# A change to a kernel

A Trainium2 kernel in Tile. Each change is traced through the code before it is run; then its result is given, and at the end why.

## The inputs

From the reference program:

~~~python
D_MODEL = 1024
BATCH = 1
SEQ = 256
DEPTH = 4
N_MIXERS = 3
N_LAYERS_A = (DEPTH + 2) // 3
N_LAYERS_B = (DEPTH + 1) // 3
N_LAYERS_C = DEPTH // 3
HEAD_DIM = 64
ROT_DIM = HEAD_DIM // 4
ROPE_THETA = 500000.0
NORM_EPS = 1e-6
NEG_INF = -1e30
Q_BLOCK = 128
DIFF_HEADS = D_MODEL // (2 * HEAD_DIM)
DIFF_QK_WIDTH = DIFF_HEADS * 2 * HEAD_DIM
DIFF_V_DIM = 2 * HEAD_DIM
DIFF_SUBLN_EPS = 1e-5
MOBA_HEADS = D_MODEL // HEAD_DIM
MOBA_BLOCK = 256
MOBA_TOPK = 3
NSA_HEADS = D_MODEL // HEAD_DIM
NSA_GROUPS = NSA_HEADS // 4
NSA_REP = NSA_HEADS // NSA_GROUPS
NSA_Q_BLOCK = 64
CMP_LEN = 32
CMP_STRIDE = 16
CMP_HIDDEN = 4 * HEAD_DIM
SLC_BLOCK = 64
SLC_TOPK = 16
WINDOW = 512
FORCED_SCORE = 1e9
NSA_KV_WIDTH = NSA_GROUPS * HEAD_DIM
NSA_IN_WIDTH = NSA_HEADS * HEAD_DIM + 6 * NSA_KV_WIDTH + 3 * NSA_HEADS
D_FF = 2816
kernel_name = "hybrid_diff_moba_nsa_macaron_trunk"
_drawn_inputs = setup_inputs
def setup_inputs(seed: int = 0) -> dict:
    key = jax.random.key(seed)
    ks = jax.random.split(key, 15)
    def nrm(k, shape):
        return jax.random.normal(k, shape, jnp.float32)
    def w(k, shape, fan_in):
        return nrm(k, shape) * fan_in ** -0.5
    return {
        "x": nrm(ks[0], (BATCH, SEQ, D_MODEL)),
        "norm_g": 1.0 + 0.05 * nrm(ks[1], (DEPTH, 6, D_MODEL)),
        "ffn_w_in": w(ks[2], (DEPTH, 2, D_MODEL, 2 * D_FF), D_MODEL),
        "ffn_w_out": w(ks[3], (DEPTH, 2, D_FF, D_MODEL), D_FF),
        "diff_w_in": w(ks[4], (N_LAYERS_A, D_MODEL, 3 * DIFF_QK_WIDTH), D_MODEL),
        "diff_w_out": w(ks[5], (N_LAYERS_A, DIFF_HEADS * DIFF_V_DIM, D_MODEL), DIFF_HEADS * DIFF_V_DIM),
        "diff_lambda": 0.1 * nrm(ks[6], (N_LAYERS_A, 4, HEAD_DIM)),
        "diff_subln": 1.0 + 0.05 * nrm(ks[7], (N_LAYERS_A, DIFF_V_DIM)),
        "moba_w_in": w(ks[8], (N_LAYERS_B, D_MODEL, 3 * MOBA_HEADS * HEAD_DIM), D_MODEL),
        "moba_w_out": w(ks[9], (N_LAYERS_B, MOBA_HEADS * HEAD_DIM, D_MODEL), MOBA_HEADS * HEAD_DIM),
        "nsa_w_in": w(ks[10], (N_LAYERS_C, D_MODEL, NSA_IN_WIDTH), D_MODEL),
        "nsa_w_out": w(ks[11], (N_LAYERS_C, NSA_HEADS * HEAD_DIM, D_MODEL), NSA_HEADS * HEAD_DIM),
        "nsa_cmp_pe": 0.2 * nrm(ks[12], (N_LAYERS_C, 2, CMP_LEN, HEAD_DIM)),
        "nsa_cmp_w1": w(ks[13], (N_LAYERS_C, 2, CMP_LEN * HEAD_DIM, CMP_HIDDEN), CMP_LEN * HEAD_DIM),
        "nsa_cmp_w2": w(ks[14], (N_LAYERS_C, 2, CMP_HIDDEN, HEAD_DIM), CMP_HIDDEN),
    }
def setup_inputs(seed=0):
    import zlib
    import numpy as np
    out = dict(_drawn_inputs(seed))
    spreads = {}
    factors = {}
    for name, (base, spread) in spreads.items():
        noise = np.random.default_rng([zlib.crc32(name.encode()), seed]).standard_normal(out[name].shape)
        drawn = base * np.exp(spread * noise) if base else spread * noise
        out[name] = jnp.asarray(drawn.astype(out[name].dtype))
    for name, factor in factors.items():
        out[name] = (out[name] * factor).astype(out[name].dtype)
    return out
~~~

## The kernel

This version passes the check below. Parts that the changes do not touch are left out, as marked.

~~~python
import math
from contextlib import ExitStack
import numpy as np
import concourse.bass as bass
import concourse.tile as tile
from concourse import mybir
F32 = mybir.dt.float32
F32R = mybir.dt.float32r
AF = mybir.ActivationFunctionType
ALU = mybir.AluOpType
AX = mybir.AxisListType
PSUM = bass.MemoryType.PSUM
P = 128
S = 256
NT = S // P
D = 1024
KD = D // P
DEPTH = 4
DH = 64
NPAIR = D // P
D_FF = 2816
ROT = 16
# ... lines 23 to 25 left out
SCALE = DH ** -0.5
NSA_IN = 2608
CMP_LEN = 32
CMP_STRIDE = 16
NC_CMP = S // CMP_STRIDE - 1
CMP_HID = 256
NGRP = 4
# ... lines 33 to 35 left out
class Trunk:
# ... lines 37 to 40 left out
        self.raw = pool("raw", 3)
        self.wt = pool("wt", 4)
        self.xp = pool("xp", 2)
        self.work = pool("work", 1)
        self.small = pool("small", 4)
        self.mm = pool("mm", 2, space=PSUM)
        self.tp = pool("tp", 2, space=PSUM)
        self.yy = pool("yy", 4, space=PSUM)
        self.n = 0
        self.consts()
    def consts(self):
# ... lines 52 to 57 left out
        self.ident = c.tile([P, P], F32, name="ident")
        nc.gpsimd.memset(self.ident, 1.0)
        nc.gpsimd.affine_select(out=self.ident, in_=self.ident, compare_op=ALU.is_equal, fill=0.0,
                                base=0, pattern=[[-1, P]], channel_multiplier=1)
        self.negh = c.tile([P, 1], F32, name="negh")
        nc.gpsimd.memset(self.negh, -0.5)
    def attn_consts(self):
        nc, c = self.nc, self.const
        self.mask = c.tile([P, S], F32, name="mask")
# ... lines 67 to 74 stand in the diff
            nc.gpsimd.affine_select(out=self.cmask[:, t], in_=self.cmask[:, t], compare_op=ALU.is_ge, fill=NEG,
                                    base=t * P - CMP_LEN + 1, pattern=[[-CMP_STRIDE, CMP_STRIDE]],
                                    channel_multiplier=1)
        self.seen = c.tile([P, 1], F32, name="seen")
        nc.gpsimd.memset(self.seen, 1.0)
        nc.gpsimd.affine_select(out=self.seen, in_=self.seen, compare_op=ALU.is_ge, fill=0.0,
                                base=1 - CMP_LEN, pattern=[[0, 1]], channel_multiplier=1)
        self.rope_t = c.tile([P, NT, 2 * ROT], F32, name="rope_t")
        nc.sync.dma_start(self.rope_t, self.a["rope"].rearrange("(t p) c -> p t c", p=P))
    def stat(self, n=1):
        self.n += 1
        return self.small.tile([P, n], F32, tag=f"st{n}", name=f"st{self.n}", bufs=8)
    def power(self, v, n=1):
        r = self.stat(n)
# ... lines 89 to 104 stand in the diff
    def product(self, out, x, units, first=True, last=True, cols=None):
        nc = self.nc
        steps = []
        for kt, (hi, lo, nk, w) in units:
            s = slice(0, w) if cols is None else cols
            for k in range(nk):
                steps += [(x[0][:, kt + k, :], hi[:, k, s]), (x[0][:, kt + k, :], lo[:, k, s]),
                          (x[1][:, kt + k, :], hi[:, k, s])]
        for i, (l, r) in enumerate(steps):
            nc.tensor.matmul(out, l, r, start=first and i == 0, stop=last and i == len(steps) - 1)
    def hilo(self, src, hi, lo):
        self.nc.scalar.copy(hi, src)
        self.nc.vector.tensor_tensor(lo, src, hi.bitcast(F32), op=ALU.subtract)
# ... lines 118 to 122 left out
    def xprep(self, t, gpre):
        nc = self.nc
        self.n += 1
        xg = self.work.tile([P, D], F32, tag="xg", name=f"xg{self.n}")
        xh = self.xp.tile([P, KD, P], F32R, tag="xh", name=f"xh{self.n}")
        xl = self.xp.tile([P, KD, P], F32R, tag="xl", name=f"xl{self.n}")
        for b in range(2):
            s = slice(b * 512, b * 512 + 512)
            nc.vector.tensor_tensor(xg[:, s], self.h[t][:, s], gpre[:, s], op=ALU.mult)
            tp = self.tp.tile([P, 4, P], F32, tag="tp", name=f"tpx{self.n}_{b}")
# ... lines 133 to 137 left out
    def mean_square(self, parts, f):
        nc = self.nc
        v = None
        for x in parts:
            self.n += 1
            junk = self.work.tile([P, 512], F32, tag="junk", name=f"junk{self.n}")
            ssq = self.stat()
# ... lines 145 to 152 left out
    def finish(self, t, y, gpost, half):
        nc = self.nc
        self.n += 1
        yg = self.work.tile([P, D], F32, tag="yg", name=f"yg{self.n}")
        for b in range(2):
            s = slice(b * 512, b * 512 + 512)
            nc.vector.tensor_tensor(yg[:, s], y[b], gpost[:, s], op=ALU.mult)
        v = self.mean_square(y, 4.0 if half else 1.0)
        r = self.power(v)
        for b in range(2):
            s = slice(b * 512, b * 512 + 512)
# ... lines 164 to 169 stand in the diff
            f, l = first and i == 0, last and i == len(steps) - 1
            for b in range(2):
                s = slice(b * 512, b * 512 + 512)
                nc.tensor.matmul(y[b], x[0][:, kt, :], hi[:, k, s], start=f, stop=False)
                nc.tensor.matmul(y[b], x[0][:, kt, :], lo[:, k, s], start=False, stop=False)
# ... lines 175 to 186 stand in the diff
            G = {}
            def in_units(c0, w):
                if w == 512:
                    return [(0, self.unit(w_in, 0, 4, c0, w)), (4, self.unit(w_in, 512, 4, c0, w))]
                return [(0, self.unit(w_in, 0, 8, c0, w))]
            def gate_up(j):
                c0, w = chunks[j]
                ug = in_units(c0, w)
                uu = in_units(D_FF + c0, w)
                order = [(0, 0), (1, 0), (0, 1), (1, 1)] if j == 0 else [(0, 0), (0, 1), (1, 0), (1, 1)]
                sl = {}
                for which, t in order:
                    ps = self.mm.tile([P, 512], F32, tag="mm", name=f"ps{l}{f}_{j}_{which}{t}")
# ... lines 200 to 208 left out
            def turn(j, t):
                n = chunks[j][1] // P
                g = G.pop((j, t))
                tp = self.tp.tile([P, 4, P], F32, tag="tp", name=f"tpg{l}{f}_{j}_{t}")
                for k in range(n):
                    nc.tensor.transpose(tp[:, k, :], g[:, k * P:(k + 1) * P], self.ident)
                gh = pool.tile([P, 4, P], F32R, tag="gh", name=f"gh{l}{f}_{j}_{t}", bufs=4)
                gl = pool.tile([P, 4, P], F32R, tag="gl", name=f"gl{l}{f}_{j}_{t}", bufs=4)
                self.hilo(tp[:, :n], gh[:, :n], gl[:, :n])
# ... lines 218 to 224 stand in the diff
                self.out_product(t, y[t], G.pop((j, t)), units, j == 0, j == len(chunks) - 1)
            last = len(chunks) - 1
            for j in range(len(chunks)):
                gate_up(j)
                turn(j, 0)
                if j:
                    u = out_units(j - 1)
# ... lines 232 to 237 left out
                if j:
                    out(j - 1, 1, u)
                if j == last:
                    out(j, 1, u2)
                    end(1, y[1])
    def attention(self, l, X, end):
        kind, j = l % 3, l // 3
# ... lines 245 to 277 stand in the diff
        src = ps.rearrange("p (h d) -> p h d", d=DH)
        for i in range(dup):
            self.nc.scalar.activation(x[:, :, i, :], src, AF.Copy, scale=r)
        return x
    def rope(self, x, t):
        g = self.nc.gpsimd
        n, half = x.shape[1], ROT // 2
        self.n += 1
        s = self.pool.tile([P, n, ROT], F32, tag="rot", name=f"rot{self.n}")
        tab = lambda a, b: self.rope_t[:, t, None, a:b].to_broadcast([P, n, b - a])
        g.tensor_tensor(s[:, :, :half], x[:, :, half:ROT], tab(ROT, ROT + half), op=ALU.mult)
        g.tensor_tensor(s[:, :, half:], x[:, :, :half], tab(ROT + half, 2 * ROT), op=ALU.mult)
        g.tensor_tensor(x[:, :, :ROT], x[:, :, :ROT], tab(0, ROT), op=ALU.mult)
        g.tensor_tensor(x[:, :, :ROT], x[:, :, :ROT], s, op=ALU.add)
    def flip(self, x):
        self.n += 1
        tp = self.tp.tile([P, 4, P], F32, tag="tp", name=f"tpf{self.n}")
        for k in range(4):
            self.nc.tensor.transpose(tp[:, k, :], x[:, k * P:(k + 1) * P], self.ident)
        return tp
    def take_q(self, c, X):
# ... lines 299 to 306 stand in the diff
        s = slice(t * P, (t + 1) * P)
        self.nc.vector.tensor_copy(self.kT[:DH, i0:i0 + 4, 0, s], tp[:DH])
        self.nc.scalar.copy(self.kT[DH:, i0:i0 + 4, 1, s], tp[DH:])
    def take_k(self, c, X):
# ... lines 311 to 346 stand in the diff
        nc.gpsimd.memset(vz, 0.0)
        def take_v(c):
            def take(t, ps):
# ... lines 350 to 388 stand in the diff
        v = pool.tile([P, NT, D], F32, name=f"v{l}", bufs=1)
        lam = pool.tile([P, 2, 2, DH], F32, name=f"lam{l}", bufs=1)
        nc.sync.dma_start(lam, self.a["diff_lambda"][j].rearrange("(a b) d -> a b d", a=2)[None]
                          .to_broadcast([P, 2, 2, DH]))
        prod = pool.tile([P, 2, DH], F32, name=f"prod{l}", bufs=1)
        nc.vector.tensor_tensor(prod, lam[:, :, 0, :], lam[:, :, 1, :], op=ALU.mult)
        ex = self.stat(2)
        nc.vector.tensor_reduce(ex, prod, op=ALU.add, axis=AX.X)
        nc.scalar.activation(ex, ex, AF.Exp)
        nlam = pool.tile([P, 1], F32, name=f"nlam{l}", bufs=1)
        nc.vector.tensor_scalar(nlam, ex[:, 1:2], ex[:, 0:1], -init, op0=ALU.subtract, op1=ALU.add)
        gsub = pool.tile([P, 1], F32, name=f"gsub{l}", bufs=1)
# ... lines 401 to 490 stand in the diff
            nc.vector.tensor_scalar(nr, X[t][1], -1.0, None, op0=ALU.mult)
            gt = gates[:, t].rearrange("p c h -> p h c")
            nc.scalar.activation(gt, ps[:, 256:].rearrange("p (h c) -> p h c", c=3), AF.Exp, scale=nr)
            gt = gates[:, t]
            nc.vector.tensor_scalar(gt, gt, 1.0, None, op0=ALU.add)
# ... lines 496 to 503 stand in the diff
                for k in range(4):
                    i = 2 * g0 + k
                    nc.tensor.matmul(ps[:, k], self.qT[:, i, t * P:(t + 1) * P], kcb[:, i // 2],
                                     start=True, stop=True)
                e = pool.tile([P, 8, 2 * nb], F32, tag="ec", name=f"ec{self.n}")
                nc.gpsimd.memset(e, 0.0)
                s = e[:, :, :nb]
                nc.vector.tensor_tensor(s, ps[:, :, :, :nb].rearrange("p a b n -> p (a b) n"),
                                        self.cmask[:, t, None, :].to_broadcast([P, 8, nb]), op=ALU.add)
                top, tot, r = self.stat(8), self.stat(8), self.stat(8)
                nc.vector.tensor_reduce(top, s, op=ALU.max, axis=AX.X)
                nc.vector.tensor_tensor(s, s, top[:, :, None].to_broadcast([P, 8, nb]), op=ALU.subtract)
                nc.scalar.activation(s, s, AF.Exp, scale=SCALE)
                nc.vector.tensor_reduce(tot, s, op=ALU.add, axis=AX.X)
# ... lines 518 to 594 stand in the diff
        nc.scalar.copy(hk, tp[:, :2, :DH])
# ... lines 596 to 603 stand in the diff
        for k in range(2):
            nc.tensor.matmul(ps, w2[:, 0, k].rearrange("p u d -> p (u d)"), hk[:, k, :], start=k == 0, stop=k == 1)
        nc.vector.tensor_copy(kcb[:DH, :, 0, :nb], ps[:DH])
        nc.vector.tensor_copy(kcb[DH:, :, 1, :nb], ps[DH:])
        ps = self.yy.tile([P, NGRP, P], F32, tag="yy", name=f"pv{l}")
        for g in range(NGRP):
# ... lines 610 to 616 left out
    def run(self, phases):
        a = self.a
        state = {}
        def prep(i, t):
            l, kind, f = phases[i]
# ... lines 622 to 627 left out
        for i, (l, kind, f) in enumerate(phases):
            X = list(state["X"])
            k = {("ffn", 0): 1, ("attn", 0): 3, ("ffn", 1): 5}[kind, f]
            gpost = self.bcast_row(a["norm_g"][l, k], "gpost")
            def end(t, y):
                self.finish(t, y, gpost, kind == "ffn")
                if i + 1 < len(phases):
                    prep(i + 1, t)
                else:
                    self.nc.sync.dma_start(a["out"][0, t * P:(t + 1) * P, :], self.h[t])
# ... lines 638 to 642 left out
def rope_table():
    half = ROT // 2
# ... lines 645 to 668 left out
~~~

## The check

Each version is built for the chip and then run in the instruction-level simulator with its race detector on. The run must end, and the outputs must be finite and agree with the reference within bounds. A version can fail by a data race, a semaphore race, a deadlock, NaN or inf, wrong values, a read of memory that it has not written, or a refusal by the build. The simulator fills memory that was never written with NaN and refuses most reads of bytes that still belong to an earlier tile. Tile gives a tile its slot at its first write; tiles of one tag take their slots in the order in which the code first writes them, while other ready work may be reordered; a deadlock over slots is found when the kernel is built.

## Change 1, to the kernel above

~~~diff
--- before.py
+++ after.py
@@ -67,8 +67,6 @@
         nc.gpsimd.memset(self.mask, 0.0)
         nc.gpsimd.affine_select(out=self.mask, in_=self.mask, compare_op=ALU.is_ge, fill=NEG,
                                 base=P, pattern=[[-1, S]], channel_multiplier=1)
-        self.kT = c.tile([P, NPAIR, 2, S], F32, name="kT")
-        nc.gpsimd.memset(self.kT, 0.0)
         self.cmask = c.tile([P, NT, CMP_STRIDE], F32, name="cmask")
         nc.gpsimd.memset(self.cmask, 0.0)
         for t in range(NT):
@@ -89,16 +87,16 @@
         src = self.negh if n == 1 else self.negh.to_broadcast([P, n])
         self.nc.gpsimd.tensor_tensor(r, v, src, op=ALU.pow)
         return r
-    def unit(self, W, r0, nk, c0, w):
+    def unit(self, W, r0, nk, c0, w, home=None):
         nc = self.nc
         self.n += 1
         raw = self.raw.tile([P, nk, w], F32, tag="raw", name=f"raw{self.n}")
         nc.sync.dma_start(raw, W[r0:r0 + nk * P, c0:c0 + w].rearrange("(k p) n -> p k n", p=P))
-        return self.split_unit(raw, nk, w)
-    def split_unit(self, raw, nk, w):
-        nc = self.nc
-        hi = self.wt.tile([P, nk, w], F32R, tag="hi", name=f"hi{self.n}")
-        lo = self.wt.tile([P, nk, w], F32R, tag="lo", name=f"lo{self.n}")
+        return self.split_unit(raw, nk, w, home or self.wt)
+    def split_unit(self, raw, nk, w, home):
+        nc = self.nc
+        hi = home.tile([P, nk, w], F32R, tag="hi", name=f"hi{self.n}")
+        lo = home.tile([P, nk, w], F32R, tag="lo", name=f"lo{self.n}")
         nc.scalar.copy(hi, raw)
         nc.vector.tensor_tensor(lo, raw, hi.bitcast(F32), op=ALU.subtract)
         return hi, lo, nk, w
@@ -164,6 +162,9 @@
             nc.vector.scalar_tensor_tensor(self.h[t][:, s], yg[:, s], r, self.h[t][:, s],
                                            op0=ALU.mult, op1=ALU.add)
     def out_product(self, t, y, x, units, first, last):
+        for _ in self.out_steps(y, x, units, first, last):
+            pass
+    def out_steps(self, y, x, units, first, last):
         nc = self.nc
         steps = [(kt + k, u, k) for kt, u in units for k in range(u[2])]
         for i, (kt, (hi, lo, _, _), k) in enumerate(steps):
@@ -175,12 +176,14 @@
             for b in range(2):
                 s = slice(b * 512, b * 512 + 512)
                 nc.tensor.matmul(y[b], x[1][:, kt, :], hi[:, k, s], start=False, stop=l)
+            yield
     def ybanks(self, t):
         self.n += 1
         return [self.yy.tile([P, 512], F32, tag="yy", name=f"y{self.n}_{t}_{b}") for b in range(2)]
     def ffn(self, l, f, X, end):
         nc = self.nc
-        with self.tc.tile_pool(name=f"ffn{l}{f}", bufs=2, reuse_waits="tile") as pool:
+        with self.tc.tile_pool(name=f"ffn{l}{f}", bufs=2, reuse_waits="tile") as pool, \
+                self.tc.tile_pool(name=f"wo{l}{f}", bufs=3, reuse_waits="tile") as wo:
             w_in, w_out = self.a["ffn_w_in"][l, f], self.a["ffn_w_out"][l, f]
             chunks = [(c, min(512, D_FF - c)) for c in range(0, D_FF, 512)]
             y = [None, None]
@@ -218,7 +221,7 @@
                 G[j, t] = (gh, gl)
             def out_units(j):
                 c0, w = chunks[j]
-                return [(k, self.unit(w_out, c0 + k * P, 2, 0, D)) for k in range(0, w // P, 2)]
+                return [(k, self.unit(w_out, c0 + k * P, 2, 0, D, wo)) for k in range(0, w // P, 2)]
             def out(j, t, units):
                 if y[t] is None:
                     y[t] = self.ybanks(t)
@@ -245,33 +248,82 @@
         with self.tc.tile_pool(name=f"attn{l}", bufs=2, reuse_waits="tile") as pool:
             self.pool = pool
             self.qT = pool.tile([P, NPAIR, S], F32, name=f"qT{l}", bufs=1)
+            self.kT = pool.tile([P, NPAIR, 2, S], F32, name=f"kT{l}", bufs=1)
+            self.nc.gpsimd.memset(self.kT, 0.0)
             self.oT = []
             for t in range(NT):
                 oh = pool.tile([P, KD, P], F32R, name=f"oh{l}_{t}", bufs=1)
                 ol = pool.tile([P, KD, P], F32R, name=f"ol{l}_{t}", bufs=1)
                 self.oT.append((oh, ol))
             w_out = self.a[("diff_w_out", "moba_w_out", "nsa_w_out")[kind]][j]
+            units = {}
             y = [None, None]
-            def out(t, units, first, last):
+            def load(k):
+                units[k] = (k, self.unit(w_out, k * P, 2, 0, D))
+            def out(t, ks, first, last):
                 if y[t] is None:
-                    y[t] = self.ybanks(t)
-                self.out_product(t, y[t], self.oT[t], units, first, last)
-            getattr(self, ("diff", "moba", "nsa")[kind])(l, j, X)
-            self.pairs(range(NPAIR // 2, NPAIR))
-            half = [(k, self.unit(w_out, k * P, 2, 0, D)) for k in (0, 2)]
-            out(0, half, True, False)
-            rest = [(k, self.unit(w_out, k * P, 2, 0, D)) for k in (4, 6)]
-            out(0, rest, False, True)
+                    pool, tag = ((self.mm, "mm"), (self.yy, "yy"))[t]
+                    self.n += 1
+                    y[t] = [pool.tile([P, 512], F32, tag=tag, name=f"y{self.n}_{t}_{b}") for b in range(2)]
+                return self.out_steps(y[t], self.oT[t], [units[k] for k in ks], first, last)
+            def early():
+                load(0)
+                load(2)
+                yield
+                yield from out(0, (0, 2), True, False)
+            main, side, quota = getattr(self, ("diff", "moba", "nsa")[kind])(l, j, X, early)
+            for s, _ in enumerate(side):
+                for _ in range(quota(s)):
+                    next(main, None)
+            for _ in main:
+                pass
+            load(4)
+            load(6)
+            if kind == 0:
+                self.drain(out(1, (0, 2), True, False))
+                self.subln()
+            self.drain(out(0, (4, 6), False, True))
             end(0, y[0])
-            out(1, half + rest, True, True)
+            self.drain(out(1, (4, 6) if kind == 0 else (0, 2, 4, 6), kind != 0, True))
             end(1, y[1])
-    def wide(self, W, X, c0, w, take, nk=4):
-        u = [(k, self.unit(W, k * P, nk, c0, w)) for k in range(0, KD, nk)]
-        for t in range(NT):
+    def drain(self, g):
+        for _ in g:
+            pass
+    def products(self, W, X, chunks, pair_first=False):
+        units = {}
+        def load(c):
+            if c < len(chunks) and c not in units:
+                c0, w, nk, _ = chunks[c]
+                units[c] = [(k, self.unit(W, k * P, nk, c0, w)) for k in range(0, KD, nk)]
+        order = [(c, t) for c in range(len(chunks)) for t in range(NT)]
+        if pair_first:
+            order[1], order[2] = order[2], order[1]
+        load(0)
+        wait = None
+        for c, t in order:
+            load(c)
+            if not pair_first or c:
+                load(c + 1)
+            w, take = chunks[c][1], chunks[c][3]
             self.n += 1
             ps = self.mm.tile([P, 512], F32, tag="mm", name=f"pw{self.n}")
-            self.product(ps[:, :w], X[t][0], u)
-            take(t, ps[:, :w])
+            yield from self.steps(ps[:, :w], X[t][0], units[c])
+            later = take(t, ps[:, :w])
+            if wait:
+                wait()
+                yield
+            wait = later
+        if wait:
+            yield
+            wait()
+    def steps(self, out, x, units):
+        nc = self.nc
+        todo = [(kt + k, u, k) for kt, u in units for k in range(u[2])]
+        for i, (kt, (hi, lo, _, w), k) in enumerate(todo):
+            nc.tensor.matmul(out, x[0][:, kt, :], hi[:, k, :], start=i == 0, stop=False)
+            nc.tensor.matmul(out, x[0][:, kt, :], lo[:, k, :], start=False, stop=False)
+            nc.tensor.matmul(out, x[1][:, kt, :], hi[:, k, :], start=False, stop=i == len(todo) - 1)
+            yield
     def natural(self, ps, r, heads, dup=1):
         self.n += 1
         x = self.pool.tile([P, heads, dup, DH], F32, tag="nat", name=f"nat{self.n}")
@@ -299,8 +351,10 @@
         def take(t, ps):
             x = self.natural(ps, X[t][1], 8)
             self.rope(x[:, :, 0, :], t)
-            tp = self.flip(x.rearrange("p h u d -> p (h u d)"))
-            self.nc.scalar.copy(self.qT[:, 4 * c:4 * c + 4, t * P:(t + 1) * P], tp)
+            def later():
+                tp = self.flip(x.rearrange("p h u d -> p (h u d)"))
+                self.nc.scalar.copy(self.qT[:, 4 * c:4 * c + 4, t * P:(t + 1) * P], tp)
+            return later
         return take
     def put_k(self, x, i0, t):
         tp = self.flip(x)
@@ -311,36 +365,77 @@
         def take(t, ps):
             x = self.natural(ps, X[t][1], 8)
             self.rope(x[:, :, 0, :], t)
-            self.put_k(x.rearrange("p h u d -> p (h u d)"), 4 * c, t)
+            return lambda: self.put_k(x.rearrange("p h u d -> p (h u d)"), 4 * c, t)
         return take
     def scores(self, i, kt, t):
         nc = self.nc
         nk = P * (t + 1)
         self.n += 1
-        ps = self.yy.tile([P, 2, S], F32, tag="yy", name=f"sc{self.n}")
-        nc.tensor.matmul(ps[:, :, :nk], self.qT[:, i, t * P:(t + 1) * P], self.kT[:, kt, :, :nk],
-                         start=True, stop=True)
-        e = self.pool.tile([P, 2, S], F32, tag="e", name=f"e{self.n}", bufs=3)
+        ps = self.yy.tile([P, 2, nk], F32, tag="yy", name=f"sc{self.n}")
+        nc.tensor.matmul(ps, self.qT[:, i, t * P:(t + 1) * P], self.kT[:, kt, :, :nk], start=True, stop=True)
+        e = self.pool.tile([P, 2, nk], F32, tag=f"e{t}", name=f"e{self.n}", bufs=3)
         top, tot = self.stat(2), self.stat(2)
         for c in range(2):
-            nc.vector.tensor_tensor_reduce(e[:, c, :nk], ps[:, c, :nk], self.mask[:, S - nk:], -SCALE, 3e38,
+            nc.vector.tensor_tensor_reduce(e[:, c, :], ps[:, c, :], self.mask[:, S - nk:], -SCALE, 3e38,
                                            op0=ALU.add, op1=ALU.min, accum_out=top[:, c:c + 1])
         for c in range(2):
-            nc.scalar.activation(e[:, c, :nk], e[:, c, :nk], AF.Exp, scale=-1.0, bias=top[:, c:c + 1],
+            nc.scalar.activation(e[:, c, :], e[:, c, :], AF.Exp, scale=-1.0, bias=top[:, c:c + 1],
                                  accum_out=tot[:, c:c + 1])
         r = self.stat(2)
         nc.vector.reciprocal(r, tot)
         return e, r
-    def turned(self, a):
+    def turned(self, a0, a1):
         nc = self.nc
         self.n += 1
         tp = self.tp.tile([P, 4, P], F32, tag="tp", name=f"tpp{self.n}")
-        for b, (t, k) in enumerate(((0, 0), (1, 0), (1, 1))):
-            nc.tensor.transpose(tp[:, b, :], a[t][:, k * P:(k + 1) * P], self.ident)
+        for b, x in enumerate((a0, a1[:, :P], a1[:, P:])):
+            nc.tensor.transpose(tp[:, b, :], x, self.ident)
         aT = self.pool.tile([P, 3, P], F32, tag="aT", name=f"aT{self.n}", bufs=3)
         (nc.scalar.copy if self.n % 2 else nc.vector.tensor_copy)(aT, tp[:, :3, :])
         return aT
-    def moba(self, l, j, X):
+    def pipeline(self, jobs, lag=2):
+        held = {}
+        for s in range(len(jobs) + lag):
+            if s >= lag:
+                held[s - lag] = jobs[s - lag][1](held[s - lag])
+            yield
+            if s < len(jobs):
+                held[s] = jobs[s][0]()
+            yield
+            if s >= lag:
+                jobs[s - lag][2](held.pop(s - lag))
+            yield
+    def mix(self, i, kt, v, coef=None, first=True, last=True, more=None):
+        nc = self.nc
+        def begin():
+            e = []
+            for t in range(NT):
+                p, r = self.scores(i, kt, t)
+                if coef is not None:
+                    nc.vector.tensor_tensor(r, r, coef[t], op=ALU.mult)
+                nc.gpsimd.tensor_tensor(p, p, r[:, :, None].to_broadcast(list(p.shape)), op=ALU.mult)
+                e.append(p)
+            return e
+        def turn(e):
+            return [self.turned(e[0][:, c, :], e[1][:, c, :]) for c in range(2)]
+        def end(aT):
+            if first:
+                self.n += 1
+                self.o = self.yy.tile([P, S], F32, tag="yy", name=f"o{self.n}")
+            o = self.o
+            if more:
+                more(o)
+            for c in range(2):
+                nc.tensor.matmul(o, v(0, c), aT[c][:, :2, :], start=first and c == 0, stop=False,
+                                 skip_group_check=True)
+                nc.tensor.matmul(o[:, P:], v(1, c), aT[c][:, 2, :], start=False, stop=last and c == 1,
+                                 skip_group_check=True)
+            if last:
+                for t in range(NT):
+                    oh, ol = self.oT[t]
+                    self.hilo(o[:, t * P:(t + 1) * P], oh[:, i, :], ol[:, i, :])
+        return begin, turn, end
+    def moba(self, l, j, X, early):
         nc = self.nc
         W = self.a["moba_w_in"][j]
         vz = self.pool.tile([P, NT, NPAIR, 3, DH], F32, name=f"vz{l}", bufs=1)
@@ -350,39 +445,19 @@
                 src = ps.rearrange("p (i e d) -> p i e d", e=2, d=DH)
                 nc.scalar.activation(vz[:, t, 4 * c:4 * c + 4, 0:3:2, :], src, AF.Copy, scale=X[t][1])
             return take
-        def pairs(span):
-            for i in span:
-                self.n += 1
-                o = self.yy.tile([P, S], F32, tag="yy", name=f"o{self.n}")
-                self.mix(o, i, i, lambda kt, c: vz[:, kt, i, c:c + 2, :].rearrange("p u d -> p (u d)"), True, True)
-                self.keep(i, o)
-        self.pairs = pairs
-        for c in range(2):
-            self.wide(W, X, c * 512, 512, self.take_q(c, X))
-            self.wide(W, X, D + c * 512, 512, self.take_k(c, X))
-            self.wide(W, X, 2 * D + c * 512, 512, take_v(c))
-            if c == 0:
-                self.pairs(range(NPAIR // 2))
-    def mix(self, o, i, kt, v, first, last, coef=None):
-        nc = self.nc
-        e = []
-        for t in range(NT):
-            p, r = self.scores(i, kt, t)
-            nk = P * (t + 1)
-            if coef is not None:
-                nc.vector.tensor_tensor(r, r, coef[t], op=ALU.mult)
-            nc.gpsimd.tensor_tensor(p[:, :, :nk], p[:, :, :nk], r[:, :, None].to_broadcast([P, 2, nk]), op=ALU.mult)
-            e.append(p)
-        for c in range(2):
-            aT = self.turned([e[0][:, c, :], e[1][:, c, :]])
-            nc.tensor.matmul(o, v(0, c), aT[:, :2, :], start=first and c == 0, stop=False, skip_group_check=True)
-            nc.tensor.matmul(o[:, P:], v(1, c), aT[:, 2, :], start=False, stop=last and c == 1,
-                             skip_group_check=True)
-    def keep(self, i, o):
-        for t in range(NT):
-            oh, ol = self.oT[t]
-            self.hilo(o[:, t * P:(t + 1) * P], oh[:, i, :], ol[:, i, :])
-    def diff(self, l, j, X):
+        def job(i):
+            return self.mix(i, i, lambda kt, c: vz[:, kt, i, c:c + 2, :].rearrange("p u d -> p (u d)"))
+        return self.three(W, X, take_v, [job(i) for i in range(NPAIR)], early)
+    def three(self, W, X, take_v, jobs, early):
+        def chunks(c):
+            return [(c * 512, 512, 4, self.take_q(c, X)), (D + c * 512, 512, 4, self.take_k(c, X)),
+                    (2 * D + c * 512, 512, 4, take_v(c))]
+        def main():
+            yield from self.products(W, X, chunks(1))
+            yield from early()
+        self.drain(self.products(W, X, chunks(0), True))
+        return main(), self.pipeline(jobs), lambda s: 3 + (s + 1) % 2 if s < 13 else 1 if s < 21 else s % 2
+    def diff(self, l, j, X, early):
         nc, pool = self.nc, self.pool
         W = self.a["diff_w_in"][j]
         init = 0.8 - 0.6 * math.exp(-0.3 * l)
@@ -401,90 +476,103 @@
         nc.sync.dma_start(gsub, self.a["diff_subln"][j][:, None])
         gs = pool.tile([P, 1], F32, name=f"gs{l}", bufs=1)
         nc.vector.tensor_scalar(gs, gsub, 1.0 - init, None, op0=ALU.mult)
+        ready = []
         def take_v(c):
             def take(t, ps):
                 nc.scalar.activation(v[:, t, c * 512:(c + 1) * 512], ps, AF.Copy, scale=X[t][1])
             return take
-        def pairs(span):
-            self.n += 1
-            o = [self.yy.tile([P, 4, P], F32, tag="yy", name=f"o{self.n}_{t}") for t in range(NT)]
-            for s, i in enumerate(span):
+        def subln():
+            while ready:
+                i, on = ready.pop(0)
+                tp = self.flip(on.rearrange("p t h d -> p (t h d)"))
+                for t in range(NT):
+                    oh, ol = self.oT[t]
+                    src = tp[:, 2 * t:2 * t + 2, :]
+                    nc.scalar.activation(oh[:, i:i + 2, :], src, AF.Copy, scale=gs)
+                    nc.vector.scalar_tensor_tensor(ol[:, i:i + 2, :], src, gs, oh[:, i:i + 2, :].bitcast(F32),
+                                                   op0=ALU.mult, op1=ALU.subtract)
+        self.subln = subln
+        def job(i):
+            def begin():
                 a = []
                 for t in range(NT):
                     e, r = self.scores(i, i, t)
-                    nk = P * (t + 1)
                     nr = self.stat()
                     nc.vector.tensor_scalar(nr, r[:, 1:2], nlam, None, op0=ALU.mult)
-                    nc.vector.tensor_scalar(e[:, 1, :nk], e[:, 1, :nk], nr, None, op0=ALU.mult)
-                    nc.vector.scalar_tensor_tensor(e[:, 0, :nk], e[:, 0, :nk], r[:, 0:1], e[:, 1, :nk],
+                    nc.gpsimd.tensor_tensor(e[:, 1, :], e[:, 1, :], nr.to_broadcast([P, e.shape[2]]), op=ALU.mult)
+                    nc.vector.scalar_tensor_tensor(e[:, 0, :], e[:, 0, :], r[:, 0:1], e[:, 1, :],
                                                    op0=ALU.mult, op1=ALU.add)
                     a.append(e[:, 0, :])
-                aT = self.turned(a)
-                vs = slice(i * P, (i + 1) * P)
-                nc.tensor.matmul(o[0][:, s, :], aT[:, 0, :], v[:, 0, vs], start=True, stop=True)
-                nc.tensor.matmul(o[1][:, s, :], aT[:, 1, :], v[:, 0, vs], start=True, stop=False)
-                nc.tensor.matmul(o[1][:, s, :], aT[:, 2, :], v[:, 1, vs], start=False, stop=True)
-            for t in range(NT):
+                return a
+            def turn(a):
+                if i % 2:
+                    subln()
+                return self.turned(*a)
+            def end(aT):
+                s = i % 2
+                if s == 0:
+                    self.n += 1
+                    self.o = self.yy.tile([P, NT, 2, P], F32, tag="yy", name=f"o{self.n}")
+                o, vs = self.o, slice(i * P, (i + 1) * P)
+                nc.tensor.matmul(o[:, 0, s, :], aT[:, 0, :], v[:, 0, vs], start=True, stop=True)
+                nc.tensor.matmul(o[:, 1, s, :], aT[:, 1, :], v[:, 0, vs], start=True, stop=False)
+                nc.tensor.matmul(o[:, 1, s, :], aT[:, 2, :], v[:, 1, vs], start=False, stop=True)
+                if s == 0:
+                    return
                 self.n += 1
-                ssq = self.stat(4)
+                o4 = o.rearrange("p t h d -> p (t h) d")
+                ssq, ms = self.stat(4), self.stat(4)
                 junk = self.work.tile([P, 512], F32, tag="junk", name=f"junks{self.n}")
-                for s in range(4):
-                    nc.scalar.activation(junk[:, :P], o[t][:, s, :], AF.Square, accum_out=ssq[:, s:s + 1])
-                ms = self.stat(4)
+                for k in range(4):
+                    nc.scalar.activation(junk[:, :P], o4[:, k, :], AF.Square, accum_out=ssq[:, k:k + 1])
                 nc.vector.tensor_scalar(ms, ssq, 1.0 / P, SUBLN_EPS, op0=ALU.mult, op1=ALU.add)
                 r = self.power(ms, 4)
-                on = pool.tile([P, 4, P], F32, tag="nat", name=f"on{self.n}")
-                nc.vector.tensor_tensor(on, o[t], r[:, :, None].to_broadcast([P, 4, P]), op=ALU.mult)
-                tp = self.flip(on.rearrange("p h d -> p (h d)"))
-                oh, ol = self.oT[t]
-                hs = slice(span[0], span[0] + 4)
-                nc.scalar.activation(oh[:, hs, :], tp, AF.Copy, scale=gs)
-                nc.vector.scalar_tensor_tensor(ol[:, hs, :], tp, gs, oh[:, hs, :].bitcast(F32),
-                                               op0=ALU.mult, op1=ALU.subtract)
-        self.pairs = pairs
-        for c in range(2):
-            self.wide(W, X, c * 512, 512, self.take_q(c, X))
-            self.wide(W, X, D + c * 512, 512, self.take_k(c, X))
-            self.wide(W, X, 2 * D + c * 512, 512, take_v(c))
-            if c == 0:
-                self.pairs(range(NPAIR // 2))
-    def nsa(self, l, j, X):
+                on = pool.tile([P, NT, 2, P], F32, tag="on", name=f"on{self.n}")
+                nc.vector.tensor_tensor(on.rearrange("p t h d -> p (t h) d"), o4,
+                                        r[:, :, None].to_broadcast([P, 4, P]), op=ALU.mult)
+                ready.append((i - 1, on))
+            return begin, turn, end
+        return self.three(W, X, take_v, [job(i) for i in range(NPAIR)], early)
+    def nsa(self, l, j, X, early):
         nc, pool, a = self.nc, self.pool, self.a
         W = a["nsa_w_in"][j]
-        q0, kc0, ks0, kw0, g0 = 0, D, D + 512, D + 1024, D + 1536
+        kc0, ks0, kw0 = D, D + 512, D + 1024
         nb = CMP_STRIDE
         vz = pool.tile([P, NT, 2, 2 * NGRP + 1, DH], F32, name=f"vz{l}", bufs=1)
         nc.gpsimd.memset(vz, 0.0)
+        gates = pool.tile([P, NT, 3, 2 * NPAIR], F32, name=f"gates{l}", bufs=1)
         kc, vc = [self.work.tile([P, NGRP, S], F32, tag=tag, name=f"{tag}c{l}") for tag in ("xg", "yg")]
         for x in (kc, vc):
             nc.gpsimd.memset(x[DH:, :, S - nb:], 0.0)
         def blocks(dst, x, t):
-            tp = self.flip(x)
-            n = P - CMP_STRIDE
+            tp = self.flip(x.rearrange("p h u d -> p (h u d)"))
+            n = P - nb
             nc.vector.tensor_copy(dst[:DH, :, t * P:(t + 1) * P], tp[:DH])
             if t == 0:
-                nc.scalar.copy(dst[DH:, :, :n], tp[DH:, :, CMP_STRIDE:])
+                nc.scalar.copy(dst[DH:, :, :n], tp[DH:, :, nb:])
             else:
                 nc.scalar.copy(dst[DH:, :, n:n + P], tp[DH:])
-        def take_c(t, ps):
-            x = self.natural(ps[:, :256], X[t][1], NGRP, 2)
+        def turning(ps, t):
+            x = self.natural(ps, X[t][1], NGRP, 2)
             for u in range(2):
                 self.rope(x[:, :, u, :], t)
-            blocks(kc, x.rearrange("p h u d -> p (h u d)"), t)
-            x = self.natural(ps[:, 256:], X[t][1], NGRP, 2)
-            blocks(vc, x.rearrange("p h u d -> p (h u d)"), t)
+            return x
         def values(branch, t, ps):
             src = ps.rearrange("p (g d) -> p g d", d=DH)
             nc.scalar.activation(vz[:, t, branch, 1::2, :], src, AF.Copy, scale=X[t][1])
-        def keys(branch, t, ps):
-            x = self.natural(ps, X[t][1], NGRP, 2)
-            for u in range(2):
-                self.rope(x[:, :, u, :], t)
-            self.put_k(x.rearrange("p h u d -> p (h u d)"), branch * NGRP, t)
+        def take_c(t, ps):
+            k = turning(ps[:, :256], t)
+            v = self.natural(ps[:, 256:], X[t][1], NGRP, 2)
+            def later():
+                blocks(kc, k, t)
+                blocks(vc, v, t)
+            return later
+        def take_k(branch, t, ps):
+            x = turning(ps, t)
+            return lambda: self.put_k(x.rearrange("p h u d -> p (h u d)"), branch * NGRP, t)
         def take_s(t, ps):
-            keys(0, t, ps[:, :256])
             values(0, t, ps[:, 256:])
-        gates = pool.tile([P, NT, 3, 2 * NPAIR], F32, name=f"gates{l}", bufs=1)
+            return take_k(0, t, ps[:, :256])
         def take_w(t, ps):
             values(1, t, ps[:, :256])
             nr = self.stat()
@@ -496,8 +584,18 @@
             nc.vector.reciprocal(gt, gt)
             if t == 0:
                 nc.vector.tensor_scalar(gt[:, 0], gt[:, 0], self.seen, None, op0=ALU.mult)
+        first = [(kc0, 512, 4, take_c), (ks0, 512, 4, take_s)]
+        self.drain(self.products(W, X, first, True))
+        room = self.cmp_blocks(l, j, kc, vc)
+        self.drain(self.products(W, X, [(0, 512, 4, self.take_q(0, X))]))
+        self.cmp_hidden(l, j, room)
+        self.drain(self.products(W, X, [(kw0, 256, 8, lambda t, ps: take_k(1, t, ps))]))
+        self.cmp_turn(l, room)
+        self.drain(self.products(W, X, [(kw0 + 256, 304, 4, take_w)]))
+        kcb, vcb = self.cmp_out(l, room)
+        comp = {}
         def compressed(g0):
-            pT = pool.tile([P, 2, S], F32, tag="pT", name=f"pT{l}_{g0}", bufs=1)
+            es = []
             for t in range(NT):
                 self.n += 1
                 ps = self.yy.tile([P, 4, 2, DH], F32, tag="yy", name=f"pc{self.n}")
@@ -518,77 +616,96 @@
                 nc.vector.reciprocal(r, tot)
                 nc.vector.tensor_tensor(r, r, gates[:, t, 0, 4 * g0:4 * g0 + 8], op=ALU.mult)
                 nc.vector.tensor_tensor(s, s, r[:, :, None].to_broadcast([P, 8, nb]), op=ALU.mult)
+                es.append(e)
+            return es
+        def comp_turn(es):
+            pT = self.work.tile([P, 2, S], F32, tag="junk", name=f"pT{self.n}")
+            for t, e in enumerate(es):
+                self.n += 1
                 tp = self.tp.tile([P, 4, P], F32, tag="tp", name=f"tpc{self.n}")
                 for g in range(2):
                     nc.tensor.transpose(tp[:, g, :], e[:, 4 * g:4 * g + 4, :].rearrange("p r n -> p (r n)"), self.ident)
                 nc.scalar.copy(pT[:, :, t * P:(t + 1) * P], tp[:, :2, :])
             return pT
-        def pairs(span):
-            g0 = span[0] // 2
-            pT = compressed(g0)
-            for i in span:
-                g = i // 2
-                self.n += 1
-                o = self.yy.tile([P, S], F32, tag="yy", name=f"o{self.n}")
-                nc.tensor.matmul(o, vcb[:, g, i % 2, :], pT[:, g - g0, :], start=True, stop=False,
+        def job(i, b):
+            g = i // 2
+            def v(kt, c):
+                return vz[:, kt, b, 2 * g + 1 - c:2 * g + 3 - c, :].rearrange("p u d -> p (u d)")
+            def more(o):
+                nc.tensor.matmul(o, vcb[:, g, i % 2, :], comp[g // 2][:, g % 2, :], start=False, stop=False,
                                  skip_group_check=True)
-                for b in range(2):
-                    self.mix(o, i, NGRP * b + g, lambda kt, c: vz[:, kt, b, 2 * g + 1 - c:2 * g + 3 - c, :].rearrange("p u d -> p (u d)"), False, b == 1,
-                             [gates[:, t, 1 + b, 2 * i:2 * i + 2] for t in range(NT)])
-                self.keep(i, o)
-        self.pairs = pairs
-        self.wide(W, X, kc0, 512, take_c)
-        kcb, vcb = self.compress(l, j, kc, vc)
-        self.wide(W, X, ks0, 512, take_s)
-        self.wide(W, X, kw0, 256, lambda t, ps: keys(1, t, ps), 8)
-        self.wide(W, X, kw0 + 256, 304, take_w)
-        self.wide(W, X, 0, 512, self.take_q(0, X))
-        self.pairs(range(NPAIR // 2))
-        self.wide(W, X, 512, 512, self.take_q(1, X))
-    def compress(self, l, j, kc, vc):
-        nc, pool, a = self.nc, self.pool, self.a
-        nb, half = CMP_STRIDE, CMP_STRIDE
-        self.n += 1
-        room = self.raw.tile([P, 2048], F32, tag="raw", name=f"room{self.n}")
-        pe = room[:half, :256].rearrange("p (c u d) -> p c u d", c=2, u=2)
-        w2 = room[:, 256:768].rearrange("p (c k u d) -> p c k u d", c=2, k=2, u=2)
-        hid = room[:, 768:1024]
-        e = room[:, 1024:1280]
-        hk = room[:, 1280:1408].rearrange("p (k x) -> p k x", k=2)
-        peT = room[:, 1408:1440].rearrange("p (c l) -> p c l", c=2)
-        hv = self.work.tile([P, 2, NGRP, 4, 2 * nb], F32, tag="gpre", name=f"hv{l}")
+            coef = [gates[:, t, 1 + b, 2 * i:2 * i + 2] for t in range(NT)]
+            begin, turn, end = self.mix(i, NGRP * b + g, v, coef, b == 0, b == 1, more if b == 1 else None)
+            half, at = i // 4, (i % 4, b)
+            def begin2():
+                if at == (0, 0):
+                    comp[half] = compressed(2 * half)
+                return begin()
+            def turn2(e):
+                if at == (0, 1):
+                    comp[half] = comp_turn(comp[half])
+                return turn(e)
+            return begin2, turn2, end
+        def main():
+            yield from self.products(W, X, [(512, 512, 4, self.take_q(1, X))])
+            yield from early()
+        jobs = [job(i, b) for i in range(NPAIR) for b in range(2)]
+        return main(), self.pipeline(jobs), lambda s: s % 4 != 3 if s < 25 else s >= 30 and s % 5 == 0
+    def cmp_blocks(self, l, j, kc, vc):
+        nc, a = self.nc, self.a
+        nb = CMP_STRIDE
+        self.n += 1
+        raw = self.raw.tile([P, 2048], F32, tag="raw", name=f"room{self.n}")
+        room = {
+            "pe": raw[:nb, :256].rearrange("p (c u d) -> p c u d", c=2, u=2),
+            "w2": raw[:, 256:768].rearrange("p (c k u d) -> p c k u d", c=2, k=2, u=2),
+            "hid": raw[:, 768:1024],
+            "e": raw[:, 1024:1280],
+            "hk": raw[:, 1280:1408].rearrange("p (k x) -> p k x", k=2),
+            "peT": raw[:, 1408:1440].rearrange("p (c l) -> p c l", c=2),
+        }
+        pe, peT = room["pe"], room["peT"]
         nc.sync.dma_start(pe, a["nsa_cmp_pe"][j].rearrange("c (u l) d -> l c u d", u=2))
         for u in range(2):
-            nc.sync.dma_start(w2[:, :, :, u, :], a["nsa_cmp_w2"][j].rearrange("c (k p) d -> p c k d", p=P))
+            nc.sync.dma_start(room["w2"][:, :, :, u, :], a["nsa_cmp_w2"][j].rearrange("c (k p) d -> p c k d", p=P))
         tp = self.tp.tile([P, 4, P], F32, tag="tp", name=f"tppe{l}")
         for c in range(2):
-            nc.tensor.transpose(tp[:, c, :half], pe[:, c].rearrange("l u d -> l (u d)"), self.ident[:half, :half])
-        nc.vector.tensor_copy(peT, tp[:, :2, :half])
-        xh = self.wt.tile([P, half, P], F32R, tag="hi", name=f"xbh{l}")
-        xl = self.wt.tile([P, half, P], F32R, tag="lo", name=f"xbl{l}")
+            nc.tensor.transpose(tp[:, c, :nb], pe[:, c].rearrange("l u d -> l (u d)"), self.ident[:nb, :nb])
+        nc.vector.tensor_copy(peT, tp[:, :2, :nb])
+        xh = self.wt.tile([P, nb, P], F32R, tag="hi", name=f"xbh{l}")
+        xl = self.wt.tile([P, nb, P], F32R, tag="lo", name=f"xbl{l}")
         for c, x in enumerate((kc, vc)):
-            x = x.rearrange("p g (n l) -> p g n l", l=half)
+            x = x.rearrange("p g (n l) -> p g n l", l=nb)
             for g in range(NGRP):
-                nc.vector.tensor_tensor(x[:, g], x[:, g], peT[:, c, None, :].to_broadcast([P, nb, half]), op=ALU.add)
+                nc.vector.tensor_tensor(x[:, g], x[:, g], peT[:, c, None, :].to_broadcast([P, nb, nb]), op=ALU.add)
                 s = slice(c * DH + g * nb, c * DH + (g + 1) * nb)
                 self.hilo(x[:, g].rearrange("p n l -> p l n"), xh[:, :, s], xl[:, :, s])
+        room["x"] = xh, xl
+        return room
+    def cmp_hidden(self, l, j, room):
+        nc = self.nc
+        hid, e = room["hid"], room["e"]
         for c in range(2):
             ps = self.mm.tile([P, 512], F32, tag="mm", name=f"psh{l}_{c}")
-            W1 = a["nsa_cmp_w1"][j, c].rearrange("(u l d) f -> u d l f", u=2, d=DH)
+            W1 = self.a["nsa_cmp_w1"][j, c].rearrange("(u l d) f -> u d l f", u=2, d=DH)
             units = []
-            for k in range(0, half, 8):
+            for k in range(0, CMP_STRIDE, 8):
                 self.n += 1
                 raw = self.raw.tile([P, 8, CMP_HID], F32, tag="raw", name=f"raw{self.n}")
                 for u in range(2):
                     nc.sync.dma_start(raw[u * DH:(u + 1) * DH], W1[u, :, k:k + 8, :])
-                units.append((k, self.split_unit(raw, 8, CMP_HID)))
-            self.product(ps[:, :CMP_HID], (xh, xl), units)
+                units.append((k, self.split_unit(raw, 8, CMP_HID, self.wt)))
+            self.drain(self.steps(ps[:, :CMP_HID], room["x"], units))
             s = slice(c * DH, (c + 1) * DH)
             nc.scalar.activation(e[s], ps[s, :CMP_HID], AF.Exp, scale=-1.0)
             nc.vector.tensor_scalar(e[s], e[s], 1.0, None, op0=ALU.add)
             nc.vector.reciprocal(e[s], e[s])
             nc.vector.tensor_tensor(hid[s], ps[s, :CMP_HID], e[s], op=ALU.mult)
+    def cmp_turn(self, l, room):
+        nc, nb = self.nc, CMP_STRIDE
+        hid, hk = room["hid"], room["hk"]
         tp = self.tp.tile([P, 4, P], F32, tag="tp", name=f"tph{l}")
+        hv = self.work.tile([P, 2, NGRP, 4, 2 * nb], F32, tag="xg", name=f"hv{l}")
         nc.gpsimd.memset(hv, 0.0)
         for k in range(2):
             nc.tensor.transpose(tp[:, k, :], hid[:, k * P:(k + 1) * P], self.ident)
@@ -596,8 +713,12 @@
         for k in range(2):
             for r in range(4):
                 nc.vector.tensor_copy(hv[:, k, :, r, :nb], tp[:, k, DH:].rearrange("p (g n) -> p g n", n=nb))
-        kcb = pool.tile([P, NGRP, 2, DH], F32, name=f"kcb{l}", bufs=1)
-        vcb = pool.tile([P, NGRP, 2, P], F32, name=f"vcb{l}", bufs=1)
+        room["hv"] = hv
+    def cmp_out(self, l, room):
+        nc, nb = self.nc, CMP_STRIDE
+        w2, hk, hv = room["w2"], room["hk"], room["hv"]
+        kcb = self.pool.tile([P, NGRP, 2, DH], F32, name=f"kcb{l}", bufs=1)
+        vcb = self.work.tile([P, NGRP, 2, P], F32, tag="yg", name=f"vcb{l}")
         nc.gpsimd.memset(kcb, 0.0)
         nc.gpsimd.memset(vcb, 0.0)
         ps = self.yy.tile([P, NGRP, nb], F32, tag="yy", name=f"pk{l}")
~~~

### Trace

1. The hunks, in order.
   - `attn_consts` loses `kT` (8*2*256*4 = 16 KiB).
   - `unit`/`split_unit` take a pool `home`.
   - The body of `out_product` becomes the generator `out_steps`.
   - `ffn` gains pool `wo` (3 bufs) for the w_out splits.
   - `attention` allocates and clears `kT`, interleaves `main` with `side` by `quota`, and puts y[0] in `mm` and y[1] in `yy`.
   - `wide` becomes `products`/`steps`. The takes return a deferred `later`.
   - `scores` gets tags e0/e1. `turned` takes two operands.
   - `pipeline`, `three` and `early` are new, and `mix` is rewritten.
   - `diff` packs two heads and both t into one `o` bank, adds tag `on`, and defers `subln`.
   - `nsa` is reordered, with `pT` in `junk`.
   - `compress` is cut into four parts, with `hv` in `xg` and `vcb` in `yg`.

2. Does chunk 1 of q, k and v exist before its first reader in `three`? The segments of `main` are counted by `next`. Tile (q,0) uses 1-8. (q,1) uses 9-16, and its `wait()` is in 17. (k,0) uses 18-25, with the flip of q t=1 in 26. (k,1) uses 27-34, with the flip of k t=0 in 35. (v,0) uses 36-43, with the flip of k t=1 in 44. (v,1) uses 45-52, and its take runs in segment 53, which also loads w_out units 0 and 2. Output steps kt = 0..3 are segments 54-57. The quota for s = 0..12 gives 7*4 + 6*3 = 46. Job 4 begins at side step 3*4+1 = 13, after 46 segments; segment 44 is the last it needs. Job 4 ends at side step 20, after 46+7 = 53 segments, and 53 is exactly the take of v t=1. Both hold, the second with nothing to spare.

3. Does `early` read `oT` before it is written? Segment 54 runs after side step 20, 55 after 21, 56 after 23 and 57 after 25. In `moba`, job 3 ends at 3*5+2 = 17, so kt 0..3 exist. In `diff`, `oT` is written only by `subln`. `end(1)` at 11 appends heads 0,1, and `turn(3)` at 15 flushes them. `end(3)` at 17 appends 2,3, and `turn(5)` at 21 flushes them. kt=2 is read at 23, after 21. Heads 4,5 flush at `turn(7)`, step 27. Heads 6,7 flush in `self.subln()`, placed before `out(0, (4, 6))`; the earlier `out(1, (0, 2))` reads only kt 0..3.

4. The same for `nsa`. Tile t=0 takes 8 segments, t=1 reaches 16, the first flip is in 17, a bare yield is 18, and the second flip and the w_out loads are in 19. Output steps are 20-23. The quota over s = 0..24 drops 3,7,11,15,19,23: 19 segments. Job 8, i=4, begins at side step 25 and also calls `compressed(2)`; 19 segments are done, so q head pairs 4..7 exist. Segment 20 runs after side step 30; job 7, (i=3, b=1), ends at 29. The booleans passed to `range` count as 0 or 1.

5. Is `comp` ready? `compressed` runs in the begin of job 0, `comp_turn` in the turn of job 1, and `more` first reads in the end of job 1. For half 1 these are jobs 8, 9 and 9. pT of half 0 is last read by job 7's end (s=9), before half 1's pT is written in job 9's turn (s=11), so one `junk` slot suffices. `ec` holds two tiles in two slots.

6. PSUM. mm 2 + tp 2 + yy 4 = 8 banks. y[0] takes both mm banks in segment 54, after the last product's take. y[1] takes two yy banks after the pipeline has ended. During a nsa pair one bank is `o` and two hold scores; `compressed` starts at s=0 and s=8, between pairs. In `mix` the only start=True covers all of `o` at b=0, c=0; b=1 and `more` use start=False, so they accumulate. The Trainium skill's PSUM page says a start clears written bits over the whole bank, which raises the question for the packed `o` of `diff`. There each group is closed before the next start in that bank: `o[:, 0, s]` is one matmul, then `o[:, 1, s]` is started and completed. Cleared bits leave the data intact, so the readout is right.

7. Could `nat` with 2 slots deadlock in nsa? `take_c` at t=0 holds two tiles (k, v); `take_s` at t=0 writes a third before `later` is emitted for the first two. The third waits for the transposes of k. Those need only k, its rope and a free tp bank, none depending on the third tile. Even with ScalarE in order, PE reaches them after product (1,0). The fourth needs v's transposes. The fifth needs the third's flip, whose tp bank is freed by copies that precede the fifth. No cycle.

8. Weight slots. `pair_first` in `three` loads chunk 2 while chunk 0 is still needed by (0,1): six units for four slots. Product (0,1) needs only chunk 0's units and the mm bank freed by the first take; it does not depend on chunk 2, so the wait resolves. w_out units 0,2,4,6 fill four slots exactly. `wo`: u has 2 units, u2 for the 256-wide last chunk has 1, three together. `room` and xbh/xbl hold one raw, one hi and one lo slot across the q product, which needs two more of each: raw 3 of 3, hi and lo 3 of 4.

9. e0/e1 with 3 bufs: at begin of job s, job s-2 has been transposed, leaving s-1 and s live. aT has two tiles live in mix. `on` is flushed two turns later, before its second successor.

10. Aliases in `work`. `hv` (1024 floats) follows kc, last read in `cmp_blocks`; `vcb` (1024 floats) follows vc, also read there. Their last reads precede `finish` and the next `xprep`. `kcb`, `vcb`, `hv` are memset before use; `kT` is memset each layer before `put_k`, so its opposite halves are zero.

11. Legality. The new GpSimd multiply in `diff` works on e and nr, both in SBUF. GpSimd still reads no PSUM. The feature order of `on`, (t h d), matches `tp[:, 2t:2t+2]` and `oh[:, i:i+2]`.

12. Space. Attention gains kT 16, e0 3 and, for diff, on 4 KiB. It loses kT from the constants; nsa also loses vcb 4 and pT 2. ffn gains 48 and loses 16 KiB. The ffn tiles between 200 and 208 and some pools are left out, so the total cannot be formed.

13. The riskiest access is the interleaving. The v take lands in segment 53 just before job 4's end, and the diff `oT` read at kt=2 follows `turn(5)`; the quota lambda closes both. Slot waits resolve and no data fault appears. What remains is the unprinted ffn space total. The forecast is a pass.

Verdict before the run: it passes the check (chance of passing: 83 in 100).

### Result

The version passed the check.

## Why change 1 passed

A near version read memory that it had not written, or went out of bounds:

~~~text
RuntimeError: Attempt to read data for sbuf tensor qT2_9022 (id: 1373) accessed memory that's potentially conflicting with
  - g20_5_0_8784 (line 208, 
~~~

From that version to this one:

~~~diff
--- before.py
+++ after.py
@@ -651,5 +651,5 @@
             yield from early()
         jobs = [job(i, b) for i in range(NPAIR) for b in range(2)]
-        return main(), self.pipeline(jobs), lambda s: s % 4 != 3 if s < 24 else s >= 30 and s % 5 == 0
+        return main(), self.pipeline(jobs), lambda s: s % 4 != 3 if s < 25 else s >= 30 and s % 5 == 0
     def cmp_blocks(self, l, j, kc, vc):
         nc, a = self.nc, self.a
~~~

One of the tightest places is `nsa`. The last piece of `qT` for head pairs 4 to 7 at t=1 is written by the final `wait()` in `products`, which runs in the 19th `next(main, None)`: 8 steps for t=0, 8 for t=1, one for the first flip, one bare `yield`, then the second flip. Job 8, with i=4, begins at side step 3*8+1 = 25, and its `begin2` first calls `compressed(2 * half)` with half 1, that is `compressed(2)`, which reads head pairs 4 to 7.

The line `s % 4 != 3 if s < 25` grants steps 0 to 24 less 3, 7, 11, 15, 19, 23, so 19 segments. There is no spare.

With `s < 24`, step 24 yields 0 and only 18 segments are issued. The t=1 half is then read before the code writes it. The message fits: a read of `qT2_9022` touches bytes conflicting with `g20_5_0_8784`, an earlier tile. It names no reading instruction; the `compressed` matmul at t=1 is the likely one.

The deciding rule comes from the code and the stated check: the write must be issued before the read, since a tile's slot holds old bytes until written.

On a chip. No chip run of this version is shown, and a pass in the simulator leaves that open.

The trace in hindsight. The forecast was right. Step 4 decided it: "the second flip and the w_out loads are in 19" and "19 segments are done" both recount correctly, and step 25 is where job 8 begins. Step 2's counts of 46 and 53 also hold. Step 1 is false in "The takes return a deferred `later`": both `take_v` functions and `take_w` return nothing, which step 2's count already respects. Step 12 rested on left-out lines for the ffn space, and the result settles that doubt along with the slot questions of steps 7 and 8. Step 13 named the v take and the `diff` reads as riskiest; the near version shows that the `nsa` quota has equally no spare.

To carry over. When a change interleaves a producing generator with consumers by a quota, count the `next` calls made before each consumer begins, including bare yields and deferred writes, for every branch that has its own quota.
